# A change to a kernel

A Trainium2 kernel in raw Bass. Each change is traced through the code before it is run; then its result is given, and at the end why.

## The inputs

From the reference program:

~~~python
D_MODEL = 1024
BATCH = 1
SEQ = 512
DEPTH = 2
N_META = 16
BLOCK = 128
WINDOW = 128
RET_HEADS = 8
RET_QK_DIM = D_MODEL // 16
RET_V_DIM = D_MODEL // 8
ATT_Q_HEADS = 8
ATT_KV_HEADS = 2
ATT_GROUP = ATT_Q_HEADS // ATT_KV_HEADS
ATT_HEAD_DIM = D_MODEL // 16
ROPE_DIM = ATT_HEAD_DIM // 4
ROPE_THETA = 500000.0
XPOS_THETA = 10000.0
D_FF = 4 * D_MODEL
EPS = 1e-6
NEG_INF = -1e30
RET_QK = RET_HEADS * RET_QK_DIM
RET_V = RET_HEADS * RET_V_DIM
ATT_Q = ATT_Q_HEADS * ATT_HEAD_DIM
ATT_KV = ATT_KV_HEADS * ATT_HEAD_DIM
SPLITS = (RET_QK, RET_QK, RET_V, RET_V, ATT_Q, ATT_KV, ATT_KV, D_MODEL, D_MODEL)
D_IN = sum(SPLITS)
DEPTH_2 = 1
CHUNK = 64
MEM_LEN = 256
CONV_W = 4
GDN_HEADS = 4
GDN_DK = 128
GDN_DV = 128
GDN_QK = GDN_HEADS * GDN_DK
GDN_VD = GDN_HEADS * GDN_DV
LRU_DIM = D_MODEL // 2
LRU_BLOCKS = 8
LRU_BW = LRU_DIM // LRU_BLOCKS
LRU_C = 8.0
MIX_DIM = GDN_VD + LRU_DIM
IN_SPLITS = (3 * GDN_QK, GDN_VD, GDN_HEADS, GDN_HEADS, LRU_DIM, LRU_DIM)
XA_HEADS = 4
def setup_inputs(seed=0):
    out = dict(first_inputs(seed))
    for name, value in second_inputs(seed + 1).items():
        if name != "x":
            out[name + "_2"] = value
    return out
def setup_inputs(seed=0):
    import zlib
    import numpy as np
    out = dict(_drawn_inputs(seed))
    spreads = {}
    factors = {'attn_sink': 8.0,
     'gdn_norm_w_2': 5.519,
     'lru_conv_b_2': 5.298,
     'lru_ba_2': 8.0,
     'lru_bx_2': 8.0,
     'norm_xattn_w_2': 8.0,
     'norm_mem_w_2': 8.0,
     'norm_ffn_w_2': 10.461}
    for name, (base, spread) in spreads.items():
        noise = np.random.default_rng([zlib.crc32(name.encode()), seed]).standard_normal(out[name].shape)
        drawn = base * np.exp(spread * noise) if base else spread * noise
        out[name] = __import__('jax').numpy.asarray(drawn.astype(out[name].dtype))
    for name, factor in factors.items():
        out[name] = (out[name] * factor).astype(out[name].dtype)
    return out
~~~

## The kernel

This version passes the check below. Parts that the changes do not touch are left out, as marked.

~~~python
import concourse.bass as bass
from concourse import mybir
from contextlib import ExitStack
D, TT, NM = 1024, 528, 16
C_OFF, N = {}, 0
for _n, _w in [("ident", 128), ("ones", 128), ("onesm", 128), ("eps", 1), ("iota", 128), ("permR", 128), ("permA", 128),
               ("cosR", 528), ("sinR", 528), ("cosA", 528), ("sinA", 528), ("rel", 928),
               ("mA", 400), ("mB", 272), ("mC", 144)]:
    C_OFF[_n] = (N, _w)
    N += _w
C_W = N
C_S = 513
# ... lines 13 to 24 left out
        self.name, self.sem, self.n, self.known, self.seen = name, sem, 0, known, seen
    def tick(self, *event):
        self.n += 1
        if event:
            self.mark(*event)
        return 1
    def mark(self, *event):
        self.seen[self.name, event] = self.n
    def at(self, *event):
        return self.known.get((self.name, event), 1)
class Ring:
    def __init__(self, name, bufs, engines, known, seen):
        self.name, self.engines, self.known, self.seen = name, {q.name: q for q in engines}, known, seen
        self.slots, self.i = [[b, j, None, 0] for j, b in enumerate(bufs)], -1
    def back(self, event):
        return [(self.engines[q], n) for q, n in self.known.get((self.name, "back", event), [])]
    def take(self, *event):
        self.i = (self.i + 1) % len(self.slots)
        slot = self.slots[self.i]
        back = self.back(slot[2])
        slot[2] = event
        slot[3] += 1
        self.seen[self.name, event] = (slot[0], slot[1], slot[3])
        return slot[0], back
    def of(self, *event):
        return self.known.get((self.name, event), self.slots[0])[0]
    def number(self, *event):
        return self.known.get((self.name, event), (0, 0, 1))[1]
    def turn(self, *event):
        return self.known.get((self.name, event), (0, 0, 1))[2]
    def give(self, q, *event):
        self.seen.setdefault((self.name, "back", event), []).append((q.name, q.n))
# ... lines 57 to 59 left out
    def add(self, slot):
        self.slots.append(slot)
def program(nc, A, out, known, seen):
    F, U32, FR = mybir.dt.float32, mybir.dt.uint32, mybir.dt.float32r
    ALU, ACT, AX = mybir.AluOpType, mybir.ActivationFunctionType, mybir.AxisListType
    MUL, ADD, SUB, MAX, MIN = ALU.mult, ALU.add, ALU.subtract, ALU.max, ALU.min
    ctx = ExitStack()
    with ctx:
        MH = ctx.enter_context(nc.sbuf_tensor("MH", [128, MHW], F))
        PSM = ctx.enter_context(nc.psum_tensor("PSM", [128, 8, 512], F))
# ... lines 70 to 73 left out
        UX = ctx.enter_context(nc.sbuf_tensor("UX", [128, 16 * TT], FR))
        with nc.sbuf_tensor("CN", [128, C_W - C_S], F) as CN:
            with (nc.sbuf_tensor("QK", [128, 24 * TT], F) as QK,
                  nc.sbuf_tensor("WK", [128, 11696], F) as WK):
                pass
            with (nc.sbuf_tensor("SG", [128, 16 * TT], F) as SG,
                  nc.sbuf_tensor("GOH", [128, 8 * TT], FR) as GOH,
                  nc.sbuf_tensor("GOL", [128, 8 * TT], FR) as GOL,
                  nc.sbuf_tensor("TM", [128, 3248], F) as TM,
                  nc.sbuf_tensor("OA", [128, 8 * TT], FR) as OA):
                pass
            with (nc.sbuf_tensor("HD", [128, 16 * TT], FR) as HD,
# ... lines 86 to 94 left out
        with (nc.sbuf_tensor("AC", [128, 3 * 1024], FR) as AC,
              nc.sbuf_tensor("MQ", [128, STAGE - 3072], F) as MQ):
# ... lines 97 to 103 left out
        T, V, S, G = (Progress(n, sem(n), known, seen) for n in ("pe_done", "dve_done", "act_done", "pool_done"))
# ... lines 105 to 121 left out
        at = [0]
# ... lines 123 to 127 left out
        hT = [MH[:, k * TT:k * TT + TT] for k in range(8)]
# ... lines 129 to 131 left out
        uh = [UX[:, k * TT:k * TT + TT] for k in range(8)]
        ul = [UX[:, (8 + k) * TT:(8 + k) * TT + TT] for k in range(8)]
        con = {n: MH[:, oS_ + o:oS_ + o + w] if o < C_S else CN[:, o - C_S:o - C_S + w] for n, (o, w) in C_OFF.items()}
        eps = con["eps"]
# ... lines 136 to 141 left out
        ps = ring("ps", [0, 2, 4, 6])
        def pv(b, n, rows=128):
            return PSM[0:rows, b:b + 2, 0:264] if n == TT else PSM[0:rows, b, 0:n]
        def fv(ap, n):
            return ap.rearrange("p (a b) -> p a b", a=2) if n == TT else ap
        def segs(n):
            return [(0, 0, 264), (1, 264, 528)] if n == TT else [(0, 0, n)]
        def gemm(e, b, lhs, rhs, n, rows=128):
            for s, lo, hi in segs(n):
                for k in range(len(lhs)):
                    m = e.matmul(PSM[0:rows, b + s, 0:hi - lo], lhs[k], rhs[k][:, lo:hi],
                                 start=(k == 0), stop=(k == len(lhs) - 1))
            return m
# ... lines 155 to 159 left out
        order, first = [], {}
# ... lines 161 to 185 left out
        class Halves:
# ... lines 187 to 192 left out
            def rest(self, i):
                return G if i in self.pooled else V
# ... lines 195 to 201 left out
            def act(self, e, k):
                for i in range(self.made.get("act", 0), min(k + 1, len(order))):
                    p, back = self.parts.take(i)
                    e.wait_ge(self.loaded[i % 3], 16 * (i // 3 + 1))
                    for q, v in back:
                        e.wait_ge(q.sem, v)
                    e.activation(p[:, 0:1024], self.raw.of(i), ACT.Copy).then_inc(S.sem, S.tick("w", i))
                    self.made["act"] = i + 1
            def dve(self, e, k):
                for i in range(self.made.get("dve", 0), min(k + 1, len(order))):
                    self.made["dve"] = i + 1
                    if i in self.pooled:
                        continue
                    p = self.parts.of(i)
                    e.wait_ge(S.sem, S.at("w", i))
                    e.tensor_tensor(p[:, 1024:2048], self.raw.of(i), p[:, 0:1024].bitcast(F), SUB).then_inc(
                        V.sem, V.tick("w", i))
                    self.raw.give(V, i)
# ... lines 220 to 229 left out
        W = Halves()
        def tile_pe(e, event, i, ws, xs, n, rows=128, ready=None, last=True):
# ... lines 232 to 237 left out
            for k in range(kk):
                if ready:
                    ready(k)
                for s_, lo, hi in segs(n):
                    dst = PSM[0:rows, b + s_, 0:hi - lo]
# ... lines 243 to 246 left out
            if last:
                W.parts.give(T, i)
        def us(lo=0, n=TT):
            return [u[:, lo:lo + n] for u in uh], [u[:, lo:lo + n] for u in ul]
        def halves_act(e, tag, tmps, n, between=lambda k: None):
            for k in range(8):
                between(k)
                e.wait_ge(V.sem, V.at("u", tag, k))
                e.activation(uh[k][:, 0:n], tmps[k % 3][:, 0:n], ACT.Copy).then_inc(S.sem, S.tick("uh", tag, k))
        def halves_dve(e, tag, src, w, rs, tmps, n, between=lambda k: None):
            e.wait_ge(S.sem, S.at("rstd", tag))
            for k in range(10):
                between(k)
                if k < 8:
                    if k >= 3:
                        e.wait_ge(V.sem, V.at("ul", tag, k - 3))
                    e.scalar_tensor_tensor(out=tmps[k % 3][:, 0:n], in0=src[k], scalar=w(k), in1=rs[:, 0:n], op0=MUL,
                                           op1=MUL).then_inc(V.sem, V.tick("u", tag, k))
                if k >= 2:
                    e.wait_ge(S.sem, S.at("uh", tag, k - 2))
                    e.tensor_tensor(ul[k - 2][:, 0:n], tmps[(k - 2) % 3][:, 0:n], uh[k - 2][:, 0:n].bitcast(F),
                                    SUB).then_inc(V.sem, V.tick("ul", tag, k - 2))
        def u_ready(e, tag):
            return lambda k: e.wait_ge(V.sem, V.at("ul", tag, k))
        def norm_act(e, tag, tiles, n, rs, sqs, scale, ready, count=8):
            for k in range(count):
                if k == 0:
                    ready()
                if k >= len(sqs):
                    e.wait_ge(T.sem, T.at("ss", tag, k - len(sqs)))
                e.activation(sqs[k % len(sqs)][:, 0:n], tiles[k], ACT.Square).then_inc(S.sem, S.tick("sq", tag, k))
            rstd_act(e, tag, n, rs, scale, "ss", count - 1)
        def rstd_act(e, tag, n, rs, scale, *done):
            e.wait_ge(T.sem, T.at(done[0], tag, *done[1:]))
            e.activation(fv(rs[:, 0:n], n), pv(ps.of("ss", tag), n), ACT.Ln, bias=eps, scale=scale).then_inc(S.sem, S.tick())
            ps.give(S, "ss", tag)
            e.wait_ge(S.sem, S.n)
            e.activation(rs[:, 0:n], rs[:, 0:n], ACT.Exp, scale=-0.5).then_inc(S.sem, S.tick("rstd", tag))
        def norm_pe(e, tag, n, sqs, count=8):
            b, back = ps.take("ss", tag)
# ... lines 287 to 289 left out
            for k in range(count):
                e.wait_ge(S.sem, S.at("sq", tag, k))
                part(e, b, con["ones"], sqs[k % len(sqs)], n, k, count).then_inc(T.sem, T.tick("ss", tag, k))
        def scaled_dve(e, tag, dst, src, w, rs, n):
            e.wait_ge(S.sem, S.at("rstd", tag))
            for k in range(8):
                e.scalar_tensor_tensor(out=dst[k], in0=src[k], scalar=w(k), in1=rs[:, 0:n], op0=MUL,
                                       op1=MUL).then_inc(V.sem, V.tick("scaled", tag, k))
        def cut(n):
            return [(0, 264), (264, 528)] if n == TT else [(0, n // 2), (n // 2, n)]
        def bank(b, n, h):
            lo, hi = cut(n)[h]
            return PSM[:, b + h, 0:hi - lo] if n == TT else PSM[:, b, lo:hi]
        class Sums:
            def __init__(self, tag, n, acc, ring_):
                self.tag, self.cut, self.acc, self.ring = tag, cut(n), acc, ring_
            def buf(self, h, k):
                lo, hi = self.cut[h]
                return (self.ring[(7 * h + k - 1) % len(self.ring)] if k else self.acc)[:, lo:hi]
            def square(self, e, h, k, src):
                j = 7 * h + k - 1 - len(self.ring)
                if k and j >= 0:
                    e.wait_ge(G.sem, G.at("acc", self.tag, j // 7, j % 7 + 1))
                e.activation(self.buf(h, k), src, ACT.Square).then_inc(S.sem, S.tick("sq", self.tag, h, k))
            def add(self, e, h, k):
                if k:
                    e.wait_ge(S.sem, S.at("sq", self.tag, h, k))
                    if k > 1:
                        e.wait_ge(G.sem, G.at("acc", self.tag, h, k - 1))
                    a = self.buf(h, 0)
                    e.tensor_tensor(a, a, self.buf(h, k), ADD).then_inc(G.sem, G.tick("acc", self.tag, h, k))
            def total(self, e, h, b):
                e.wait_ge(G.sem, G.at("acc", self.tag, h, 7))
# ... lines 323 to 329 stand in the diff
        oQR, oKR, oV, oQA, oKA, oVA = place(4 * TT), place(4 * TT), place(5 * 1024), place(4 * TT), place(TT), place(640)
        qr = [QK[:, oQR + k * TT:oQR + k * TT + TT] for k in range(4)]
        kr = [QK[:, oKR + k * TT:oKR + k * TT + TT] for k in range(4)]
        qa = [QK[:, oQA + k * TT:oQA + k * TT + TT] for k in range(4)]
        ka = QK[:, oKA:oKA + TT]
        vR = QK[:, oV:oV + 5120].rearrange("p (j n) -> p j n", j=5)
        vA = QK[:, oVA:oVA + 640].rearrange("p (j n) -> p j n", j=5)
# ... lines 337 to 352 left out
        tm = [TM[:, k * TT:k * TT + TT] for k in range(6)]
        mo = [QK[:, (16 + k) * TT:(17 + k) * TT] for k in range(8)]
# ... lines 355 to 361 left out
        def in_pe(e, l):
            norm_pe(e, ("pre", l), TT, sq3)
            i0 = first["in", l]
            def perm(r):
                dst, kind, lo = rots(l)[r]
                m = TT - lo
                b, back = ps.take("perm", l, r)
# ... lines 369 to 371 left out
                gemm(e, b, [con["perm" + kind]], [rx[r % 3][:, 0:m]], m).then_inc(T.sem, T.tick("perm", l, r))
            def tok(t):
                n, cs, _ = toks()[t]
                parts = [W.both(i0 + c, n) for c in cs]
                wh, wl = sum([p[0] for p in parts], []), sum([p[1] for p in parts], [])
                for j, (j0, nj) in enumerate(JT):
                    b, back = ps.take("tok", l, t, j)
                    for q, v in back:
                        e.wait_ge(q.sem, v)
                    e.wait_ge(V.sem, V.at("w", i0 + cs[-1]))
                    xh_, xl_ = us(j0, nj)
                    gemm(e, b, xh_ + xl_ + xh_, wh + wh + wl, n, rows=nj).then_inc(T.sem, T.tick("tok", l, t, j))
                for c in cs:
                    W.parts.give(T, i0 + c)
            for r, (dst, kind, lo) in enumerate(rots(l)):
                tile_pe(e, ("rot", l, r), i0 + r, W.both(i0 + r), us(lo, TT - lo), TT - lo,
                        ready=u_ready(e, ("pre", l)) if r == 0 else None)
# ... lines 389 to 395 left out
        def in_act(e, l):
            i0 = first["in", l]
# ... lines 398 to 402 left out
            norm_act(e, ("pre", l), hT, TT, rsX, sq3, 1.0 / D, ready)
            W.act(e, i0 + 1)
            halves_act(e, ("pre", l), ut, TT)
            def tok(t):
                n, cs, dst = toks()[t]
# ... lines 408 to 426 left out
        def in_dve(e, l):
            i0 = first["in", l]
            W.dve(e, i0 + 1)
            halves_dve(e, ("pre", l), hT, lambda k: vec(4 * l, k), rsX, ut, TT)
            def sin(r):
                dst, kind, lo = rots(l)[r]
# ... lines 433 to 441 left out
            def tok(t):
                n, cs, dst = toks()[t]
# ... lines 444 to 582 left out
                    e.wait_ge(S.sem, S.at("rstd", ("ret", l, h - 2)))
# ... lines 584 to 611 left out
        def att_pe(e, l):
            us_ = units(l)
            held = ps.drop()
            freed = ps.back(held[2])
            for u in range(len(us_) + 4):
# ... lines 617 to 641 left out
                    m.then_inc(T.sem, T.tick("at", l, u - 2))
                if u >= 3 and u - 3 < len(us_):
# ... lines 644 to 651 left out
                    dst = PSM[p0:p0 + 64, 7, 0:16] if n < 0 else PSM[p0:p0 + 64, 6, 128 * n:128 * n + 128]
                    e.wait_ge(V.sem, V.at("pt", l, u - 3))
                    e.wait_ge(S.sem, S.at("pt", l, u - 3))
                    e.matmul(dst, vA[0:16, 0, 64 * half:64 * half + 64], pt[0:16, 0:nq], start=True, stop=False,
                             skip_group_check=True)
# ... lines 657 to 673 left out
                    e.wait_ge(T.sem, T.at("at", l, u - 4))
                e.tensor_copy(sc_r[u % 4][0:nq, o:o + 1], MH[0:nq, so + h:so + h + 1]).then_inc(G.sem, G.tick("sink", l, u))
            stage_end(G, ("att", l))
        def att_dve(e, l):
            us_ = units(l)
            after_all(e, ("ret", l))
            for u in range(len(us_) + 4):
# ... lines 681 to 701 left out
                    e.wait_ge(T.sem, T.at("at", l, u - 2))
                    if u >= 5:
                        e.wait_ge(T.sem, T.at("ao", l, u - 5))
                    e.tensor_copy(pt_r[(u - 2) % 3][0:16, 0:nq], PSM[0:16, ps.of("at", l, u - 2) + 1, 0:nq]).then_inc(
                        V.sem, V.tick("pt", l, u - 2))
                    ps.give(V, "at", l, u - 2)
                if u >= 3 and u - 3 < len(us_):
                    a, n, half = us_[u - 3]
                    if n == 3 and half == 1:
                        e.wait_ge(S.sem, S.at("oah", l, a))
                        e.tensor_tensor(oal[a][:, 16:], PSM[:, 6, 0:512], oah[a][:, 16:].bitcast(F), SUB).then_inc(
                            V.sem, V.tick("oal", l, a))
                        if l == 0:
                            e.tensor_tensor(oal[a][:, 0:16], PSM[:, 7, 0:16], oah[a][:, 0:16].bitcast(F), SUB).then_inc(
# ... lines 716 to 722 left out
        def att_act(e, l):
            us_ = units(l)
            after_all(e, ("ret", l))
            for u in range(len(us_) + 4):
                if u < len(us_):
# ... lines 728 to 732 left out
                    e.activation(s[0:nq, 0:o + 1], s[0:nq, 0:o + 1], ACT.Exp, bias=y[0:nq, 0:1],
                                 accum_out=y[0:nq, 1:2]).then_inc(S.sem, S.tick("exp", l, u))
                if 2 <= u < len(us_) + 2:
                    a, n, half = us_[u - 2]
                    q0, nq, ks, mask, blk = shape(n)
                    nb, b = len(blk), ps.of("at", l, u - 2)
                    src = PSM[:, b, 0:128 * nb].rearrange("p (i q) -> p i q", q=128)[:, :, 0:nq]
                    dst = pt_r[(u - 2) % 3][:, 128:128 + 128 * nb].rearrange("p (i q) -> p i q", q=128)[:, :, 0:nq]
                    e.wait_ge(T.sem, T.at("at", l, u - 2))
                    if u >= 5:
                        e.wait_ge(T.sem, T.at("ao", l, u - 5))
                    e.activation(dst, src, ACT.Copy).then_inc(S.sem, S.tick("pt", l, u - 2))
                    ps.give(S, "at", l, u - 2)
                if u >= 3 and u - 3 < len(us_):
                    a, n, half = us_[u - 3]
                    if n == 3 and half == 1:
                        e.wait_ge(T.sem, T.at("ao", l, u - 3))
                        e.activation(oah[a][:, 16:], PSM[:, 6, 0:512], ACT.Copy).then_inc(S.sem, S.tick("oah", l, a))
                        if l == 0:
                            e.activation(oah[a][:, 0:16], PSM[:, 7, 0:16], ACT.Copy).then_inc(S.sem, S.tick("oah", l, a))
# ... lines 753 to 755 left out
                for f in fill_at(l, u):
# ... lines 757 to 759 left out
                    e.activation(fv(sg[f][:, 0:n], n), pv(ps.of("gate", l, f), n), ACT.Copy).then_inc(
# ... lines 761 to 769 left out
        def mix_pe(e, l):
# ... lines 771 to 776 left out
            for p in range(4):
# ... lines 778 to 780 left out
                    tile_pe(e, ("yr", l, o), i + a, W.both(i + a), go, n,
                            ready=(lambda k: e.wait_ge(V.sem, V.at("gol", l, k))) if o == 0 else None)
                if p == 0:
                    e.wait_ge(V.sem, V.at("oal", l, 3))
                wh, wl = W.both(i + 2, 256)
                for a in range(2):
                    cs = slice(128 * a, 128 * a + 128)
# ... lines 788 to 799 stand in the diff
                e.wait_ge(q.sem, v)
            seen["ps", ("ss", ("turn", l))] = (nb, held[1], 0)
            for h, (lo, hi) in enumerate(cut(n)):
                for o in range(8):
                    i = first["mo", l] + 8 * h + o
                    tile_pe(e, ("mo", l, h, o), i, W.both(i), us(lo, hi - lo), hi - lo,
# ... lines 806 to 825 stand in the diff
                        e.wait_ge(V.sem, V.at("ul", ("ffpre", l), 0, k))
# ... lines 827 to 887 stand in the diff
            def scaled(h, k):
# ... lines 889 to 899 stand in the diff
                e.scalar_tensor_tensor(out=ul[k][:, lo:hi], in0=hT[k][:, c0 + lo:c0 + hi], scalar=vec(4 * l + 2, k),
                                       in1=uh[k][:, lo:hi].bitcast(F), op0=MUL, op1=SUB).then_inc(
# ... lines 902 to 942 stand in the diff
            after_all(e, ("att", l))
            for o in range(8):
                e.activation(goh[o][:, c0:], oS[o][:, 0:n], ACT.Copy).then_inc(S.sem, S.tick("goh", l, o))
            def open_(f):
                e.activation(sg[f][:, 0:n], sg[f][:, 0:n], ACT.Sigmoid).then_inc(S.sem, S.tick("open", l, f))
            for f in (14, 15):
# ... lines 949 to 951 left out
                e.activation(fv(sg[f][:, 0:n], n), pv(ps.of("gate", l, f), n), ACT.Sigmoid).then_inc(
# ... lines 953 to 955 left out
            def mixed(o):
                e.wait_ge(G.sem, G.at("mixed", l, o))
                e.activation(uh[o][:, 0:n], sg[o][:, 0:n], ACT.Copy).then_inc(S.sem, S.tick("mxh", l, o))
# ... lines 959 to 972 left out
        def mix_dve(e, l):
# ... lines 974 to 976 left out
            for o in range(8):
                e.wait_ge(S.sem, S.at("goh", l, o))
                e.tensor_tensor(gol[o][:, 0:n], oS[o][:, 0:n], goh[o][:, c0:].bitcast(F), SUB).then_inc(
# ... lines 980 to 982 left out
            def rest(o):
                e.wait_ge(S.sem, S.at("mxh", l, o))
                e.tensor_tensor(ul[o][:, 0:n], sg[o][:, 0:n], uh[o][:, 0:n].bitcast(F), SUB).then_inc(
                    V.sem, V.tick("mxl", l, o))
            for p in range(4):
                i = first["mix", l, p]
                for name, f in (("yr", 2 * p), ("yr", 2 * p + 1), ("ya", 8 + 2 * p), ("ya", 9 + 2 * p)):
# ... lines 990 to 992 left out
                    e.tensor_tensor(fv(sg[f][:, 0:n], n), pv(ps.of(name, l, o), n), fv(sg[f][:, 0:n], n),
# ... lines 994 to 997 left out
                    if name == "yr" and p:
                        rest(o - 2)
            rest(6)
            rest(7)
            turn_dve(e, l)
            stage_end(V, ("mix", l))
        def mix_pool(e, l):
            n = TT - 16 * l
            after_all(e, ("att", l))
            for o in range(8):
                e.wait_ge(V.sem, V.at("ya", l, o))
                e.tensor_tensor(sg[o][:, 0:n], sg[o][:, 0:n], sg[8 + o][:, 0:n], ADD).then_inc(
                    G.sem, G.tick("mixed", l, o))
            turn_pool(e, l)
            stage_end(G, ("mix", l))
        fy = [FY[:, k * TT:k * TT + TT] for k in range(8)]
        hd = [HD[:, 2 * k * TT:2 * k * TT + 2 * TT] for k in range(8)]
        ft = [FT[:, k * TT:k * TT + TT] for k in range(7)]
        sqf, rsf, ftmp = ft[0:3], ft[3], ft[4:7]
        def ff_pe(e, l):
# ... lines 1018 to 1026 stand in the diff
                for d in range(8):
                    i = first["down", l, g] + d // 2
                    cs = slice(128 * (d % 2), 128 * (d % 2) + 128)
                    wh, wl = W.both(i, 256)
                    if d == 0:
                        e.wait_ge(V.sem, V.at("ffa", l, g, 3))
                    tile_pe(e, ("down", l, g, d), i, ([w[:, cs] for w in wh], [w[:, cs] for w in wl]), xs, n,
                            last=(d % 2 == 1))
            for g in range(9):
                if g < 8:
                    up(g)
                if g >= 1:
                    down(g - 1)
            norm_pe(e, ("ffpost", l), n, sqf)
            stage_end(T, ("ff", l))
        def ff_act(e, l):
            c0 = 16 * l
            n = TT - c0
            if l == 1:
                after_all(e, ("mix", l))
                e.dma_start(sb(oC2, C2_W), A["consts2"]).then_inc(con2_in, 16)
                e.dma_start(wab, A["w_ab"]).then_inc(ab_in, 16)
                e.dma_start(sb(owl, 1024), A["w_lru"]).then_inc(ab_in, 16)
            def hidden(i):
                g = i // 4
# ... lines 1052 to 1058 stand in the diff
                    W.act(e, first["up", l, g] + c + 3)
                    if c >= 1:
                        hidden(i - 1)
                hidden(4 * g + 3)
            for g in range(9):
                if g < 8:
                    up(g)
                if g >= 1:
                    W.act(e, first["down", l, g - 1] + 3 + 2)
            norm_act(e, ("ffpost", l), [y[:, 0:n] for y in fy], n, rsf, sqf, 1.0 / D,
                     lambda: e.wait_ge(V.sem, V.at("y", l, 7)))
            stage_end(S, ("ff", l))
# ... lines 1071 to 1077 stand in the diff
        def ff_dve(e, l):
            c0 = 16 * l
            n = TT - c0
# ... lines 1081 to 1097 stand in the diff
                rest(4 * g + 3)
            def down(g):
                for d in range(8):
                    if d % 2 == 0:
                        W.dve(e, first["down", l, g] + d // 2 + 2)
                    y, src = fv(fy[d][:, 0:n], n), pv(ps.of("down", l, g, d), n)
                    e.wait_ge(T.sem, T.at("down", l, g, d))
                    if g == 0:
                        e.tensor_copy(y, src).then_inc(V.sem, V.tick("y", l, d))
                    else:
                        e.tensor_tensor(y, src, y, ADD).then_inc(V.sem, V.tick("y", l, d))
                    ps.give(V, "down", l, g, d)
            for g in range(9):
                if g < 8:
                    up(g)
                if g >= 1:
                    down(g - 1)
            e.wait_ge(S.sem, S.at("rstd", ("ffpost", l)))
            for k in range(8):
                e.wait_ge(V.sem, V.n)
                e.scalar_tensor_tensor(out=fy[k][:, 0:n], in0=fy[k][:, 0:n], scalar=vec(4 * l + 3, k),
                                       in1=rsf[:, 0:n], op0=MUL, op1=MUL).then_inc(V.sem, V.tick())
                e.wait_ge(V.sem, V.n)
                e.tensor_tensor(hT[k][:, c0:], hT[k][:, c0:], fy[k][:, 0:n], ADD).then_inc(V.sem, V.tick("h2", l, k))
            stage_end(V, ("ff", l))
        at[0] = 128
        oq, ok, ov, oz, oxr, ogt = (place(2048) for _ in range(6))
        okt, ovt, owt, ost, oT = place(2048), place(2048), place(2048), place(512), place(10 * 512)
        at[0] = STAGE - 2048 - 416 - C2_W
# ... lines 1127 to 1160 left out
        ident4 = con["ident"].unsqueeze(1).to_broadcast([128, 4, 128])
        def conv_of(o):
            return (xr[o], 88 + 4 * o, 104 + o) if o < 4 else ((q_ + k_ + v_)[o - 4], 40 + 4 * (o - 4), None)
        def add_dve(e, tag):
            for o in range(8):
                W.dve(e, first[tag] + o + 3)
                e.wait_ge(T.sem, T.at(tag, o))
                e.tensor_tensor(xT[o], PSM[:, ps.of(tag, o), 0:T2], xT[o], ADD).then_inc(V.sem, V.tick(tag, o))
                ps.give(V, tag, o)
        def mxp_pe(e):
            norm_pe(e, "mx", T2, sqN)
            i0 = first["in2"]
# ... lines 1173 to 1189 left out
                    gemm(e, b + n, [con["ones"]], [usq[(2 * p + n) % 4]], T2).then_inc(T.sem, T.tick("uss", 2 * p + n))
# ... lines 1191 to 1196 left out
            for j in range(4):
                for kk in range(8):
                    xh_, xl_ = (u[kk][:, 128 * j:128 * j + 128] for u in (uh, ul))
                    wh, wl = (w[:, 8 * kk:8 * kk + 8] for w in wabs)
                    dst = PSM[:, b, 8 * j:8 * j + 8]
# ... lines 1202 to 1217 left out
            e.matmul(PSM[:, b, 16:32], con["ones"], g, start=True, stop=True,
                     skip_group_check=True).then_inc(T.sem, T.tick("gc"))
# ... lines 1220 to 1235 left out
                part(e, b, con["ones"], msq[k], 256, k, 8).then_inc(T.sem, T.tick("ss", "xm", k))
# ... lines 1237 to 1249 left out
                    m.then_inc(T.sem, T.tick("tm", j, n))
        def mxp_act(e):
            i0 = first["in2"]
# ... lines 1253 to 1273 left out
            def square(i):
                if i >= 4:
                    e.wait_ge(T.sem, T.at("uss", i - 4))
                e.activation(usq[i % 4], (q_ + k_)[i], ACT.Square).then_inc(S.sem, S.tick("usq", i))
# ... lines 1278 to 1304 left out
            e.activation(tm2, tm2, ACT.Ln, bias=con["ones"][:, 0:1]).then_inc(S.sem, S.tick())
            e.activation(lt[:, 0:4], lt[:, 0:4], ACT.Ln, bias=con["ones"][:, 0:1]).then_inc(S.sem, S.tick("lt"))
# ... lines 1307 to 1358 left out
            e.wait_ge(T.sem, T.at("ss", "xm", 7))
            e.activation(mrs, PSM[:, ps.of("ss", "xm"), 0:256], ACT.Ln, bias=eps, scale=1.0 / D).then_inc(S.sem, S.tick())
# ... lines 1361 to 1364 left out
            e.activation(mrs, mrs, ACT.Exp, scale=-0.5).then_inc(S.sem, S.tick("rstd", "xm"))
# ... lines 1366 to 1375 left out
                e.wait_ge(V.sem, V.at("scaled", "xm", k))
# ... lines 1377 to 1385 left out
                    e.wait_ge(T.sem, T.at("tm", j, n))
                    e.activation(dst[j], PSM[:, ps.of("tm", j, n), 0:512], ACT.Copy).then_inc(S.sem, S.tick("tm", j, n))
                    ps.give(S, "tm", j, n)
        def mxp_dve(e):
            i0 = first["in2"]
# ... lines 1391 to 1395 left out
            def conv(o):
                d, w, bias = conv_of(o)
# ... lines 1398 to 1503 left out
        def half_pe(e, event, i, h, k0, ready=None):
            wh, wl = W.both(i, 256)
# ... lines 1506 to 1551 left out
        def onorm_act(e, t):
# ... lines 1553 to 1556 left out
            e.activation(ors_.rearrange("p (a b) -> p a b", a=2), PSM[:, b:b + 2, :], ACT.Ln, bias=eps,
                         scale=1.0 / 128).then_inc(S.sem, S.tick())
# ... lines 1559 to 1582 left out
        def gdn_pe(e):
# ... lines 1584 to 1589 left out
                gemm(e, b, [con["ones"]], [E], T2).then_inc(T.sem, T.tick("row", j))
# ... lines 1591 to 1602 left out
            def first_half(j, w, n):
# ... lines 1604 to 1608 left out
                for h in range(4):
                    m = e.matmul(PSM[:, b, 128 * h:128 * h + 128], hs(E, h), hs(XT[j], h), start=True, stop=True,
                                 skip_group_check=True)
                m.then_inc(T.sem, T.tick("n1", j, n))
            def second_half(j, w, n):
# ... lines 1614 to 1620 left out
                for h in range(4):
                    m = e.matmul(PSM[:, b, 128 * h:128 * h + 128], hs(X, h), hs(N1, h), start=True, stop=True,
                                 skip_group_check=True)
                m.then_inc(T.sem, T.tick("d2", j, n))
                if n < 6:
                    for h in range(4):
                        m = e.matmul(PSM[:, b + 1, 128 * h:128 * h + 128], hs(N1, h), hs(X, h), start=True, stop=True,
                                     skip_group_check=True)
                    m.then_inc(T.sem, T.tick("d1", j, n))
            def close(j, w):
# ... lines 1631 to 1636 left out
                for h in range(4):
                    m = e.matmul(PSM[:, b, 128 * h:128 * h + 128], hs(Kb, h), hs(XT[j], h), start=True, stop=True,
                                 skip_group_check=True)
                m.then_inc(T.sem, T.tick("nw", j))
            def step(j):
# ... lines 1642 to 1647 left out
                for h in range(4):
                    m = e.matmul(hs(PSM[:, b], h), hs(XT[j], h), hs(vtm[j], h), start=True, stop=(j == 0),
                                 skip_group_check=True)
                    if j:
                        m = e.matmul(hs(PSM[:, b], h), hs(nwT[j], h), hs(st, h), start=False, stop=True,
                                     skip_group_check=True)
# ... lines 1654 to 1806 left out
            def scaled(j, w):
                Aa, X, N1, Kb, E = bufs[w]
                for h in range(4):
                    c = 4 * j + h
                    e.tensor_scalar(hs(Kb, h), hs(ktm[j], h), bg[:, c:c + 1], None, MUL).then_inc(G.sem, G.tick())
                yield
                e.wait_ge(G.sem, G.n)
                for h in range(4):
                    c = 4 * j + h
                    e.tensor_scalar(hs(ktm[j], h), hs(ktm[j], h), dl[:, c:c + 1], None, MUL).then_inc(G.sem, G.tick())
                yield
                for h in range(4):
                    c = 4 * j + h
                    e.tensor_scalar(hs(vtm[j], h), hs(vtm[j], h), beta[:, c:c + 1], None, MUL).then_inc(
                        G.sem, G.tick("ready", j))
                yield
# ... lines 1823 to 1839 left out
                    e.wait_ge(S.sem, S.at("tm", 3, 1))
# ... lines 1841 to 1915 left out
                         256).then_inc(T.sem, T.tick("xs", u))
# ... lines 1917 to 1943 left out
                e.activation(sqX[k], xT[k], ACT.Square).then_inc(S.sem, S.tick("sq", "xq", k))
# ... lines 1945 to 2007 left out
                    e.wait_ge(T.sem, T.at("xs", u))
                    e.tensor_reduce(y[:, 0:1], PSM[:, ps.of("xs", u), 0:256], AX.X, MAX, negate=True).then_inc(
                        V.sem, V.tick("xmax", u))
# ... lines 2011 to 2027 left out
        at[0] = 0
# ... lines 2029 to 2054 left out
        at[0] = oGb + 8192
# ... lines 2056 to 2064 left out
        ORDER = [3, 0, 1, 2]
# ... lines 2066 to 2418 left out
            def rest(i):
                e.wait_ge(S.sem, S.at("ah", i))
                e.tensor_tensor(acts[i % 3][:, 512:512 + TD], gact[i % 4][:, 0:TD], acts[i % 3][:, 0:TD].bitcast(F),
                                SUB).then_inc(V.sem, V.tick("al", i))
# ... lines 2423 to 2547 left out
                e.wait_ge(V.sem, V.at("scaled", "f", 7))
# ... lines 2549 to 2601 left out
    def put(n, a, at=0):
# ... lines 2603 to 2616 left out
    I = {k: np.asarray(v) for k, v in inputs.items()}
# ... lines 2618 to 2676 left out
        before, known = known, {}
# ... lines 2678 to 2682 left out
~~~

## The check

Each version is built for the chip and then run in the instruction-level simulator with its race detector on. The run must end, and the outputs must be finite and agree with the reference within bounds. A version can fail by a data race, a semaphore race, a deadlock, NaN or inf, wrong values, a read of memory that it has not written, or a refusal by the build. The simulator fills memory that was never written with NaN and refuses most reads of bytes that still belong to an earlier tile.

## Change 1, to the kernel above

~~~diff
--- before.py
+++ after.py
@@ -323,7 +323,6 @@
                 lo, hi = self.cut[h]
                 e.matmul(PSM[:, b, 0:hi - lo], con["ones"], self.buf(h, 0), start=True, stop=True,
                          skip_group_check=True).then_inc(T.sem, T.tick("total", self.tag, h))
-        PIECES = {1: [0], 2: [1], 3: [2, 3], 4: [4], 5: [5, 6], 6: [7]}
         def pieces(o):
             return PIECES.get(o, [])
         at[0] = 0
@@ -788,12 +787,12 @@
                     tile_pe(e, ("ya", l, 2 * p + a), i + 2, ([w[:, cs] for w in wh], [w[:, cs] for w in wl]), at_, n,
                             last=(a == 1))
             turn_pe(e, l)
+        PIECES = {2: [0], 3: [1, 2], 4: [3], 5: [4, 5], 6: [6], 7: [7]}
         def sums_of(l):
-            n = TT - 16 * l
-            return Sums(("post", l), n, tm[3], tm[0:3]), Sums(("ffpre", l), n, tm[4], sqf)
+            return Sums(("post", l), TT - 16 * l, tm[3], tm[0:3])
         def turn_pe(e, l):
             n = TT - 16 * l
-            post, pre = sums_of(l)
+            post = sums_of(l)
             held = ps.drop()
             nb = held[0]
             for q, v in ps.back(held[2]):
@@ -806,20 +805,23 @@
                             ready=(lambda k: e.wait_ge(V.sem, V.at("mxl", l, k))) if (h, o) == (0, 0) else None)
                     if (h, o) == (1, 0):
                         post.total(e, 0, nb)
+            held[2] = ("ss", ("turn", l))
+            ps.add(held)
             i0 = first["up", l, 0]
-            slots = []
-            for c in range(3):
-                b, back = ps.take("up", l, 0, c)
-                for q, v in back:
-                    e.wait_ge(q.sem, v)
-                slots.append(b)
+            slots = {}
             def three(c, k, h):
                 lo, hi = cut(n)[h]
                 (wh, wl), dst = W.both(i0 + c), bank(slots[c], n, h)
                 e.matmul(dst, wh[k], uh[k][:, lo:hi], start=(k == 0), stop=False, skip_group_check=True)
                 e.matmul(dst, wh[k], ul[k][:, lo:hi], start=False, stop=False, skip_group_check=True)
-                return e.matmul(dst, wl[k], uh[k][:, lo:hi], start=False, stop=(k == 7), skip_group_check=True)
-            for c in range(3):
+                m = e.matmul(dst, wl[k], uh[k][:, lo:hi], start=False, stop=(k == 7), skip_group_check=True)
+                if (h, k) == (1, 7):
+                    m.then_inc(T.sem, T.tick("up", l, 0, c))
+                    W.parts.give(T, i0 + c)
+            for c in range(4):
+                slots[c], back = ps.take("up", l, 0, c)
+                for q, v in back:
+                    e.wait_ge(q.sem, v)
                 e.wait_ge(V.sem, V.at("w", i0 + c))
                 for k in range(8):
                     if c == 0:
@@ -827,61 +829,64 @@
                     three(c, k, 0)
                 if c == 0:
                     post.total(e, 1, nb + 1)
-            for k in range(8):
-                e.wait_ge(V.sem, V.at("ul", ("ffpre", l), 1, k))
-                for c in range(3):
-                    m = three(c, k, 1)
-                    if k == 7:
-                        m.then_inc(T.sem, T.tick("up", l, 0, c))
-                        W.parts.give(T, i0 + c)
-            for h in range(2):
-                e.wait_ge(S.sem, S.at("ln", ("post", l), h))
-                pre.total(e, h, nb + h)
-            held[2] = ("ss", ("turn", l))
-            ps.add(held)
+            for cs in ((0, 1), (2,), (3,)):
+                for k in range(8):
+                    if 0 in cs:
+                        e.wait_ge(V.sem, V.at("ul", ("ffpre", l), 1, k))
+                    for c in cs:
+                        three(c, k, 1)
             stage_end(T, ("mix", l))
         def turn_act(e, l):
             c0 = 16 * l
             n = TT - c0
-            post, pre = sums_of(l)
+            post = sums_of(l)
             def root(h):
                 lo, hi = cut(n)[h]
                 e.wait_ge(T.sem, T.at("total", ("post", l), h))
                 e.activation(tm[5][:, lo:hi], PSM[:, ps.of("ss", ("turn", l)) + h, 0:hi - lo], ACT.Ln, bias=eps,
-                             scale=1.0 / D).then_inc(S.sem, S.tick("ln", ("post", l), h))
+                             scale=1.0 / D).then_inc(S.sem, S.tick())
+                if h:
+                    ps.give(S, "ss", ("turn", l))
                 e.wait_ge(S.sem, S.n)
                 e.activation(tm[5][:, lo:hi], tm[5][:, lo:hi], ACT.Exp, scale=-0.5).then_inc(
                     S.sem, S.tick("rstd", ("post", l), h))
             def input_(h, k):
                 lo, hi = cut(n)[h]
-                e.wait_ge(G.sem, G.at("h1", l, h, k)) if h == 0 else e.wait_ge(V.sem, V.at("h1", l, h, k))
-                if h == 1 and k == 0:
-                    e.wait_ge(T.sem, T.at("mo", l, 1, 7))
+                e.wait_ge(V.sem, V.at("h1", l, h, k))
                 e.activation(uh[k][:, lo:hi], hT[k][:, c0 + lo:c0 + hi], ACT.Copy, scale=vec(4 * l + 2, k)).then_inc(
                     S.sem, S.tick("uh", ("ffpre", l), h, k))
-                pre.square(e, h, k, hT[k][:, c0 + lo:c0 + hi])
             for h, (lo, hi) in enumerate(cut(n)):
                 for o in range(8):
-                    W.act(e, first["mo", l] + 8 * h + o + 3)
-                    e.wait_ge(V.sem, V.at("mo", l, h, o))
-                    post.square(e, h, o, mo[o][:, lo:hi])
+                    i = first["mo", l] + 8 * h + o
+                    if (h, o) == (0, 0):
+                        W.act(e, i + 3)
+                    for k in pieces(o - 1) if h else ():
+                        input_(0, k)
+                    e.wait_ge(T.sem, T.at("mo", l, h, o))
+                    y = PSM[:, ps.of("mo", l, h, o), 0:hi - lo]
+                    post.square(e, h, o, y)
+                    if h:
+                        e.activation(mo[o][:, lo:hi], y, ACT.Copy).then_inc(S.sem, S.tick("mo", l, h, o))
+                    ps.give(S, "mo", l, h, o)
+                    W.act(e, i + 4)
                     if (h, o) == (1, 0):
                         root(0)
-                    for k in pieces(o - 1) if h else ():
-                        input_(0, k)
+            for k in pieces(7):
+                input_(0, k)
             root(1)
-            W.act(e, first["up", l, 0] + 3)
             for k in range(8):
                 input_(1, k)
-            w = n // 2
-            for h in range(2):
-                e.wait_ge(T.sem, T.at("total", ("ffpre", l), h))
-            r2 = rsf[:, 0:n].rearrange("p (a b) -> p a b", a=2)
-            b = ps.of("ss", ("turn", l))
-            e.activation(r2, PSM[:, b:b + 2, 0:w], ACT.Ln, bias=eps, scale=1.0 / D).then_inc(S.sem, S.tick())
-            ps.give(S, "ss", ("turn", l))
-            e.wait_ge(S.sem, S.n)
-            e.activation(rsf[:, 0:n], rsf[:, 0:n], ACT.Exp, scale=-0.5).then_inc(S.sem, S.tick("rstd", ("ffpre", l)))
+            for k in range(8):
+                if k >= 4:
+                    e.wait_ge(G.sem, G.at("acc", ("ffpre", l), k - 3))
+                e.activation((sqf[(k - 1) % 3] if k else tm[4])[:, 0:n], hT[k][:, c0:], ACT.Square).then_inc(
+                    S.sem, S.tick("sq", ("ffpre", l), k))
+            for c in range(4):
+                e.wait_ge(T.sem, T.at("up", l, 0, c))
+                e.activation(fv(xs(c)[:, 0:n], n), pv(ps.of("up", l, 0, c), n), ACT.Relu).then_inc(
+                    S.sem, S.tick("relu", l, c))
+                ps.give(S, "up", l, 0, c)
+                W.act(e, first["up", l, 1] + c)
         def turn_dve(e, l):
             c0 = 16 * l
             n = TT - c0
@@ -889,11 +894,10 @@
                 lo, hi = cut(n)[h]
                 e.wait_ge(S.sem, S.at("rstd", ("post", l), h))
                 e.scalar_tensor_tensor(out=mo[k][:, lo:hi], in0=mo[k][:, lo:hi], scalar=vec(4 * l + 1, k),
-                                       in1=tm[5][:, lo:hi], op0=MUL, op1=MUL).then_inc(V.sem, V.tick("post", l, h, k))
-                if h:
-                    e.wait_ge(V.sem, V.n)
-                    x = hT[k][:, c0 + lo:c0 + hi]
-                    e.tensor_tensor(x, x, mo[k][:, lo:hi], ADD).then_inc(V.sem, V.tick("h1", l, h, k))
+                                       in1=tm[5][:, lo:hi], op0=MUL, op1=MUL).then_inc(V.sem, V.tick())
+                e.wait_ge(V.sem, V.n)
+                x = hT[k][:, c0 + lo:c0 + hi]
+                e.tensor_tensor(x, x, mo[k][:, lo:hi], ADD).then_inc(V.sem, V.tick("h1", l, h, k))
             def rest(h, k):
                 lo, hi = cut(n)[h]
                 e.wait_ge(S.sem, S.at("uh", ("ffpre", l), h, k))
@@ -902,41 +906,42 @@
                                            V.sem, V.tick("ul", ("ffpre", l), h, k))
             for h, (lo, hi) in enumerate(cut(n)):
                 for o in range(8):
-                    W.dve(e, first["mo", l] + 8 * h + o + 3)
-                    e.wait_ge(T.sem, T.at("mo", l, h, o))
-                    e.tensor_copy(mo[o][:, lo:hi], PSM[:, ps.of("mo", l, h, o), 0:hi - lo]).then_inc(
-                        V.sem, V.tick("mo", l, h, o))
-                    ps.give(V, "mo", l, h, o)
-                    if h:
-                        for k in pieces(o):
-                            scaled(0, k)
-                        for k in pieces(o - 2):
-                            rest(0, k)
-            for k in pieces(6):
+                    i = first["mo", l] + 8 * h + o
+                    if (h, o) == (0, 0):
+                        W.dve(e, i + 3)
+                    if h == 0:
+                        e.wait_ge(T.sem, T.at("mo", l, h, o))
+                        e.tensor_copy(mo[o][:, lo:hi], PSM[:, ps.of("mo", l, h, o), 0:hi - lo]).then_inc(
+                            V.sem, V.tick("mo", l, h, o))
+                        ps.give(V, "mo", l, h, o)
+                    for k in pieces(o - 1) if h else ():
+                        rest(0, k)
+                    W.dve(e, i + 4)
+                    for k in pieces(o) if h else ():
+                        scaled(0, k)
+            for k in pieces(7):
                 rest(0, k)
             for k in range(9):
                 if k < 8:
                     scaled(1, k)
                 if k:
                     rest(1, k - 1)
-            W.dve(e, first["up", l, 0] + 3)
+            for c in range(4):
+                W.dve(e, first["up", l, 1] + c)
         def turn_pool(e, l):
-            c0 = 16 * l
-            n = TT - c0
-            post, pre = sums_of(l)
-            lo, hi = cut(n)[0]
+            n = TT - 16 * l
+            post = sums_of(l)
             for h in range(2):
                 for o in range(8):
                     post.add(e, h, o)
-                    if h:
-                        for k in pieces(o):
-                            x = hT[k][:, c0 + lo:c0 + hi]
-                            e.wait_ge(V.sem, V.at("post", l, 0, k))
-                            e.tensor_tensor(x, x, mo[k][:, lo:hi], ADD).then_inc(G.sem, G.tick("h1", l, 0, k))
-                        for k in pieces(o - 1):
-                            pre.add(e, 0, k)
-            for k in range(8):
-                pre.add(e, 1, k)
+            for k in range(1, 8):
+                e.wait_ge(S.sem, S.at("sq", ("ffpre", l), k))
+                if k > 1:
+                    e.wait_ge(G.sem, G.at("acc", ("ffpre", l), k - 1))
+                e.tensor_tensor(tm[4][:, 0:n], tm[4][:, 0:n], sqf[(k - 1) % 3][:, 0:n], ADD).then_inc(
+                    G.sem, G.tick("acc", ("ffpre", l), k))
+        def xs(i):
+            return tm[i] if i < 4 else ftmp[i % 3]
         def mix_act(e, l):
             c0 = 16 * l
             n = TT - c0
@@ -1018,9 +1023,15 @@
             c0 = 16 * l
             n = TT - c0
             def up(g):
-                for c in range(4) if g else (3,):
+                for c in range(4) if g else ():
                     i = first["up", l, g] + c
                     tile_pe(e, ("up", l, g, c), i, W.both(i), us(0, n), n)
+                    if (g, c) == (1, 0):
+                        b, back = ps.take("ss", ("ffpre", l))
+                        for q, v in back:
+                            e.wait_ge(q.sem, v)
+                        e.wait_ge(G.sem, G.at("acc", ("ffpre", l), 7))
+                        gemm(e, b, [con["ones"]], [tm[4]], n).then_inc(T.sem, T.tick("ss", ("ffpre", l)))
             def down(g):
                 r4 = [hd[(4 * g + i) % 8] for i in range(4)]
                 xs = [r[:, 0:n] for r in r4], [r[:, TT:TT + n] for r in r4]
@@ -1052,7 +1063,8 @@
                 e.wait_ge(G.sem, G.at("relu2", l, i))
                 if i >= 8:
                     e.wait_ge(T.sem, T.at("down", l, g - 2, 7))
-                e.activation(hd[i % 8][:, 0:n], ftmp[i % 3][:, 0:n], ACT.Copy).then_inc(S.sem, S.tick("ffh", l, i))
+                e.activation(hd[i % 8][:, 0:n], xs(i)[:, 0:n], ACT.Copy).then_inc(S.sem, S.tick("ffh", l, i))
+            rstd_act(e, ("ffpre", l), n, rsf, 1.0 / D, "ss")
             def up(g):
                 for c in range(4):
                     i = 4 * g + c
@@ -1071,7 +1083,7 @@
         def ff_pool(e, l):
             n = TT - 16 * l
             for i in range(32):
-                x = ftmp[i % 3][:, 0:n]
+                x = xs(i)[:, 0:n]
                 e.wait_ge(V.sem, V.at("relu", l, i))
                 e.tensor_tensor(x, x, x, MUL).then_inc(G.sem, G.tick("relu2", l, i))
             stage_end(G, ("ff", l))
@@ -1081,17 +1093,22 @@
             e.wait_ge(S.sem, S.at("rstd", ("ffpre", l)))
             def rest(i):
                 e.wait_ge(S.sem, S.at("ffh", l, i))
-                e.tensor_tensor(hd[i % 8][:, TT:TT + n], ftmp[i % 3][:, 0:n], hd[i % 8][:, 0:n].bitcast(F),
+                e.tensor_tensor(hd[i % 8][:, TT:TT + n], xs(i)[:, 0:n], hd[i % 8][:, 0:n].bitcast(F),
                                 SUB).then_inc(V.sem, V.tick("ffa", l, i // 4, i % 4))
             def up(g):
                 for c in range(4):
                     i = 4 * g + c
-                    e.wait_ge(T.sem, T.at("up", l, g, c))
-                    if i >= 3:
-                        e.wait_ge(V.sem, V.at("ffa", l, (i - 3) // 4, (i - 3) % 4))
-                    e.scalar_tensor_tensor(out=fv(ftmp[i % 3][:, 0:n], n), in0=pv(ps.of("up", l, g, c), n), scalar=0.0,
-                                           in1=fv(rsf[:, 0:n], n), op0=MAX, op1=MUL).then_inc(V.sem, V.tick("relu", l, i))
-                    ps.give(V, "up", l, g, c)
+                    if g == 0:
+                        e.wait_ge(S.sem, S.at("relu", l, c))
+                        e.tensor_tensor(xs(i)[:, 0:n], xs(i)[:, 0:n], rsf[:, 0:n], MUL).then_inc(V.sem, V.tick("relu", l, i))
+                    else:
+                        e.wait_ge(T.sem, T.at("up", l, g, c))
+                        if i >= 7:
+                            e.wait_ge(V.sem, V.at("ffa", l, (i - 3) // 4, (i - 3) % 4))
+                        e.scalar_tensor_tensor(out=fv(xs(i)[:, 0:n], n), in0=pv(ps.of("up", l, g, c), n), scalar=0.0,
+                                               in1=fv(rsf[:, 0:n], n), op0=MAX, op1=MUL).then_inc(
+                                                   V.sem, V.tick("relu", l, i))
+                        ps.give(V, "up", l, g, c)
                     W.dve(e, first["up", l, g] + c + 3)
                     if c:
                         rest(i - 1)
~~~

### Trace

1. Hunks in order.
   - `PIECES` moves and changes to `{2:[0],3:[1,2],4:[3],5:[4,5],6:[6],7:[7]}`.
   - `sums_of` returns only `post`.
   - `turn_pe` re-adds the held slot before the `up` takes, takes four slots instead of three, and drops `pre.total`.
   - `turn_act` squares from PSUM, copies `mo` for h=1, squares `hT` into `tm[4]`/`sqf`, and writes Relu of `up` 0..3 into `tm[0..3]`.
   - `turn_dve` copies `mo` only for h=0 and does both `h1` adds.
   - `turn_pool` sums the ffpre squares over full width.
   - `xs(i)` is new.
   - `ff_pe` computes the ffpre total after tile (1,0), and `ff_act` opens with `rstd_act`.
   - `ff_pool` and `ff_dve` use `xs`. For g=0, DVE only multiplies by `rsf`.

2. Coverage of `PIECES`: the keys give 0, 1, 2, 3, 4, 5, 6, 7, each once. ACT runs `pieces(o-1)` for o=0..7 and then `pieces(7)`. DVE runs `scaled` over `pieces(o)` and `rest` over `pieces(o-1)`, then `pieces(7)`. All eight k are made in each role. `PIECES` and `xs` are assigned in the enclosing function before these bodies are called, as far as printed. A later rebinding would be in unprinted lines.

3. Is `mo[0]` half 0 complete on DVE when `scaled(0,0)` reads it, now that `square` no longer waits for V? `scaled` waits for `S.at("rstd", ("post", l), 0)`. That follows `T total`, which PE issues after tile (1,0). With the held slot out, three slots remain, so (1,0), the ninth take, waits for the gives of (0,5). V's give is among them, and it covers copies 0..5. After the first multiply, `e.wait_ge(V.sem, V.n)` covers copies 6 and 7 before k=6 and k=7 are read. For h=1 the writer is ACT, and `rstd` h=1 is a later count on S. Closed.

4. PSUM reads for h=0: ACT's `post.square(e, h, o, y)` and DVE's `tensor_copy` both read bank `ps.of("mo",l,0,o)` after the same T event, and no wait orders them against each other. Both only read, so the bytes carry no hazard. Both give the slot (`ps.give(S...)`, `ps.give(V...)`), so PE's next write waits for both. The Trainium skill's PSUM page says reads by ScalarE and VectorE of one bank and quadrant at once collide on hardware. The check names a simulator with a race detector, and whether it counts two reads is not printed. This stays an open risk. For h=1 ACT does both reads itself.

5. Does the early `ps.add(held)` let `up` c=0 take the held banks? Attention uses banks 6 and 7 by number, which fits a drop of the last slot, bank 6, with banks 0, 2, 4 left. The body of `drop` is left out, so the starting index cannot be computed. If it restarts at -1, sixteen `mo` takes end at 15 mod 3 = 0. The slots for c=0..3 are then 1, 2, 3 (held), 0. For c=2 PE waits for the give in `root(1)`, whose Ln waits for `total` h=1, and PE has issued that after c=0. No cycle results. Only c=0 on the held slot would be fatal, and no printed line shows that.

6. Weights: `W.act(e, i + 4)` follows `T.at("mo", l, h, o)`. The older `+3` at the top of trip o needed tile o-1, and the new one needs tile o: the same distance for a ring of four. At (1,7), i+4 is `up` 3. The old code also loaded `up` 3 while PE kept 0..2, so four parts fit together. `W.act(first["up", l, 1] + c)` comes after `T.at("up", l, 0, c)`, at which part c was given.

7. Cross-engine cycle for h=1, o=3: ACT runs `input_(0,0)`, needing V `h1` 0 from DVE's trip 2. DVE's trip 2 needed `W.dve(i+4)` of trip 2, which ACT made in trip 2. DVE `rest(0,0)` in trip 3 needs `uh`, which ACT issues before it waits for tile 3. PE tile (1,3) needs only the give of (1,0) and a weight made at (0,7). It progresses.

8. Operand halves: `input_(0,k)` overwrites columns 0:264 of `uh` while PE reads 264:528, or 0:256 against 256:512 for l=1. Tile (0,7) was awaited by ACT. The removed wait for `mo` (1,7) before `input_(1,0)` is replaced by ACT's own `T.at("mo", l, 1, 7)` in the loop. DVE's `rest` waits for `uh`, so it inherits this.

9. First-half accumulation: for l=1 both halves lie in one bank. `start=(k == 0)` in half 1 clears bits and keeps data, as the Trainium skill's PSUM page states. Half 0 ends at k=7 before half 1 starts for every c, so nothing accumulates there later.
   - `up` c=0..3 use distinct slots.
   - Relu of c waits for the T tick on its (1,7) matmul.
   - c=2 and c=3 omit `ul` waits, but the (0,1) loop has passed all eight.

10. `tm[0..3]`: the last readers are Pool's post adds and PE's `total` h=1. ACT has waited for `T total` 1, itself behind G `acc` 1,7. `tm[3]` is therefore free for Relu c=3. `tm[4]` and `tm[5]` do not meet these four. By widths, HD 16·TT plus the other stage buffers (FY 8, FT 7 implied by the lists) total 31·TT, against 32·TT before TM, if laid in that order. The order is in left-out lines.

11. ffpre sum: ACT k=4 writes `sqf[0]`, last used by k=1, and waits for `acc` 1. k=7 waits for `acc` 4. Pool k=1 waits for `sq` 1, which is after `sq` 0 on S. k=2..7 wait for the previous `acc`. PE waits for `acc` 7 before its `gemm` from `tm[4]`. `hT` is complete for ACT after V `h1` 1,7.

12. `ff` opening: PE tile (1,0) takes a slot given by ACT's Relu. Then `ss` takes another, also given by S. Its tick `("ss", ("ffpre", l))` is exactly `T.at(done[0], tag)` with `done=("ss",)`. ACT writes `rsf`, then DVE passes its `rstd` wait. PE's (1,3) waits for DVE's give of (1,0), and DVE reaches it with g=0 already computed. No cycle.

13. `xs` reuse: i=4, 5, 6 use `ftmp[1]`, `[2]`, `[0]` for the first time. i=7 uses `ftmp[1]` and waits for `ffa` 4. For g=0, DVE multiplies Relu by `rsf`, and rstd is positive, so max(x,0)·r equals the old value. Pool waits for V `relu`, ACT for `relu2`, DVE `rest` for `ffh`; all use the same `xs(i)`.

14. Weighing: data and slot orders close on printed lines. The riskiest new access is the paired ACT and DVE read of the `mo` bank. For the bytes it is closed by the two `ps.give` lines that hold back PE's next write; as a collision it stays possible. The next risk is the ring index at `up` c=0. The forecast leans to a pass.

Verdict before the run: it passes the check (chance of passing: 66 in 100).

### Result

The version failed with a data race.

~~~text
PsumBankConflict: PSUM bank conflict (core 0): Activation READ(PSM) and the earlier DVE READ(PSM) both use PSUM bank 0, partitions 0-31, and nothing orders them: the earlier instruction is DVE instruction #434 and engine Activation is only synchronized with DVE instructions through #432.
Prior Instruction I-24729 : DVE TensorCopy wait:S[pe_done]>=316 out=[dt.float32@QK_set+8448:[[12672, 128], [1, 264]]] in=[dt.float32@PSM_set:[[4096, 128], [1, 264]]]  update:S[dve_done]++1
Current Instruction I-31043 : ACT Activation wait:S[pe_done]>=316 out=[dt.float32@TM_set+1584:[[3248, 128], [1, 264]]] in=[dt.float32@PSM_set:[[4096, 128], [1, 264]], 0, 1, 0] func=ActivationFunctionType.Square  update:S[act_done]++1
~~~

## Trying a fix

Step 4 found it: ACT's Square into `tm[3]` (TM+1584) and DVE's copy into `mo[0]` (QK+8448) both wait only for `pe_done` 316. ACT knows DVE through #432; the copy is #434. The repair must order every h=0 pair; the existing `V.tick("mo", l, h, o)` can.

~~~diff
--- before.py
+++ after.py
@@ -864,4 +864,6 @@
                         input_(0, k)
                     e.wait_ge(T.sem, T.at("mo", l, h, o))
+                    if h == 0:
+                        e.wait_ge(V.sem, V.at("mo", l, h, o))
                     y = PSM[:, ps.of("mo", l, h, o), 0:hi - lo]
                     post.square(e, h, o, y)
~~~

Each h=0 Square now follows the DVE copy from its bank, and both gives still hold PE back. No cycle appears: DVE's copy o needs tile o and weights that ACT made before its wait on V in trip o. For h=1 ACT alone reads the bank, and for g=0 ACT alone reads the `up` banks. What remains is a second fault behind this one, in the ring order or the overlay of `tm` with the feed-forward buffers. The forecast leans to a pass. Chance of passing: 82 in 100.

The patched version passed the check.

The run confirms the cause, and the patch cures the fault: each h=0 Square now follows DVE's copy out of the same bank. The ACT wait on `pe_done` there is now implied by the wait on V. For h=0 it puts back the wait on V that the change had removed, while the Square still reads PSUM. The patched version was not run on a chip.

## Why change 1 failed

The deciding rule is on the Trainium skill's PSUM page: two engines must not be in one bank and quadrant together, reads included. Before the change, ACT first ran `e.wait_ge(V.sem, V.at("mo", l, h, o))` and squared `mo[o]` in SBUF, so DVE was the bank's only reader. That page measured colliding ScalarE and VectorE reads: an error status and mostly wrong data. So a run of the unpatched version on a chip is open to that error and to wrong values whenever the two reads overlap.

The trace in hindsight. Step 4 found the exact pair and cited the right page, then set it aside: "whether it counts two reads is not printed". The check as printed indeed does not say so, but the page counts reads against reads. Its "the bytes carry no hazard" holds for what the bank stores, not for what colliding reads return. With no wait between the two instructions, the hazard stood in the printed code and should have decided the verdict.

Step 14 is true for the bytes that the bank stores: the two `ps.give` lines hold back PE's next write to the slot. They order neither reader against the other. Its error is that it ranked the collision as merely possible and leaned to a pass.

Step 3 saw that `square` no longer waits for V, but followed only the bytes of `mo`, not the bank that the square now reads.

Step 14's "slot orders close on printed lines" overstates step 5, which rested on an assumed restart at -1, and step 10, which rested on a layout in left-out lines. The patched version ran to the end, so the early `ps.add(held)` does not deadlock. Step 3's ninth take and step 8's column halves hold on a recount.

To carry over. When a change gives a PSUM bank another reader, as by moving an operand from an SBUF copy back to its PSUM source, list every engine that touches that bank in the same quadrants. Find a wait, or a chain of waits, that orders each pair of accesses by different engines, two reads included. A shared wait on PE's result and a release to the next writer do not order the readers.
